# A change to a kernel

A Trainium2 kernel in Tile. Each change is traced through the code before it is run; then its result is given, and at the end why.

## The inputs

From the reference program:

~~~python
D_MODEL = 1024
BATCH = 1
SEQ = 1024
DEPTH = 1
DEC_BATCH = 8
DEC_SEQ = 8
PAST_LEN = 4096
PAGE_SIZE = 128
N_HEADS = 8
N_KV_HEADS = 2
HEAD_DIM = 64
GQA_GROUP = N_HEADS // N_KV_HEADS
WINDOW = 128
ATTN_WIDTH = N_HEADS * HEAD_DIM
KV_WIDTH = N_KV_HEADS * HEAD_DIM
SCALE = HEAD_DIM ** -0.5
HG_HEADS = 4
HG_DK = 128
HG_DV = 128
HG_KEY_WIDTH = HG_HEADS * HG_DK
HG_WIDTH = HG_HEADS * HG_DV
HG_CHUNK = 64
MIX_WIDTH = ATTN_WIDTH + HG_WIDTH
IN_SPLITS = [ATTN_WIDTH, KV_WIDTH, KV_WIDTH, HG_KEY_WIDTH, HG_KEY_WIDTH, HG_WIDTH, HG_WIDTH]
IN_WIDTH = sum(IN_SPLITS)
D_FF = 2816
EPS = 1e-6
kernel_name = "hymba_swa_sink_hgrn2_macaron_step"
_drawn_inputs = setup_inputs
def setup_inputs(seed: int = 0) -> dict:
    key = jax.random.key(seed)
    ks = jax.random.split(key, 24)
    f32 = jnp.float32
    win_buf = min(WINDOW, PAST_LEN)
    def nrm(k, shape, scale):
        return jax.random.normal(k, shape, f32) * scale
    def gain(k, shape):
        return 1.0 + 0.02 * jax.random.normal(k, shape, f32)
    return {
        "x_prompt": nrm(ks[0], (BATCH, SEQ, D_MODEL), 1.0),
        "x_sample": nrm(ks[1], (DEC_BATCH, DEC_SEQ, D_MODEL), 1.0),
        "cache_k_win": nrm(ks[2], (DEPTH, DEC_BATCH, win_buf, N_KV_HEADS, HEAD_DIM), 1.0),
        "cache_v_win": nrm(ks[3], (DEPTH, DEC_BATCH, win_buf, N_KV_HEADS, HEAD_DIM), 1.0),
        "state_hgrn": nrm(ks[4], (DEPTH, DEC_BATCH, HG_HEADS, HG_DK, HG_DV), 0.5),
        "w_in": nrm(ks[5], (DEPTH, D_MODEL, IN_WIDTH), D_MODEL ** -0.5),
        "b_in": nrm(ks[6], (DEPTH, IN_WIDTH), 0.02),
        "attn_sinks": nrm(ks[7], (DEPTH, N_HEADS), 0.5),
        "attn_out_norm": gain(ks[8], (DEPTH, ATTN_WIDTH)),
        "hg_lb_logits": nrm(ks[9], (DEPTH + 1, HG_KEY_WIDTH), 0.1),
        "hg_out_norm": gain(ks[10], (DEPTH, HG_DV)),
        "w_out": nrm(ks[11], (DEPTH, MIX_WIDTH, D_MODEL), MIX_WIDTH ** -0.5),
        "ffn1_w_gu": nrm(ks[12], (DEPTH, D_MODEL, 2 * D_FF), D_MODEL ** -0.5),
        "ffn1_w_down": nrm(ks[13], (DEPTH, D_FF, D_MODEL), D_FF ** -0.5),
        "ffn2_w_gu": nrm(ks[14], (DEPTH, D_MODEL, 2 * D_FF), D_MODEL ** -0.5),
        "ffn2_w_down": nrm(ks[15], (DEPTH, D_FF, D_MODEL), D_FF ** -0.5),
        "norm_ffn1_pre": gain(ks[16], (DEPTH, D_MODEL)),
        "norm_ffn1_post": gain(ks[17], (DEPTH, D_MODEL)),
        "norm_mix_pre": gain(ks[18], (DEPTH, D_MODEL)),
        "norm_mix_post": gain(ks[19], (DEPTH, D_MODEL)),
        "norm_ffn2_pre": gain(ks[20], (DEPTH, D_MODEL)),
        "norm_ffn2_post": gain(ks[21], (DEPTH, D_MODEL)),
    }
def setup_inputs(seed=0):
    import zlib
    import numpy as np
    out = dict(_drawn_inputs(seed))
    spreads = {}
    factors = {'attn_sinks': 8.0,
     'attn_out_norm': 18.904,
     'hg_out_norm': 26.673,
     'norm_ffn1_pre': 3.224,
     'norm_ffn1_post': 4.64,
     'norm_mix_post': 11.33,
     'norm_ffn2_pre': 20.51,
     'norm_ffn2_post': 34.126}
    for name, (base, spread) in spreads.items():
        noise = np.random.default_rng([zlib.crc32(name.encode()), seed]).standard_normal(out[name].shape)
        drawn = base * np.exp(spread * noise) if base else spread * noise
        out[name] = __import__('jax').numpy.asarray(drawn.astype(out[name].dtype))
    for name, factor in factors.items():
        out[name] = (out[name] * factor).astype(out[name].dtype)
    return out
~~~

## The kernel

This version passes the check below. Parts that the changes do not touch are left out, as marked.

~~~python
from contextlib import ExitStack, nullcontext
import concourse.bass as bass
import concourse.tile as tile
from concourse import mybir
from concourse._compat import with_exitstack
from concourse.masks import make_identity
F32 = mybir.dt.float32
F32R = mybir.dt.float32r
I32 = mybir.dt.int32
U8 = mybir.dt.uint8
BF16 = mybir.dt.bfloat16
AF = mybir.ActivationFunctionType
# ... lines 13 to 15 left out
P = 128
D = 1024
KC = D // P
DFF = 2816
NJ = DFF // P
NK = NJ // 2
WIDTH = [320, 384, 384]
BLK0 = [0, 2, 5]
NPB = [2, 3, 3]
NS = 64
EPS = 1e-6
NEG = -1e30
RS = -(3 / 256) ** (1 / 15)
MAGIC = -553590190
C_F1POST, C_MPRE, C_MPOST, C_F2PRE, C_F2POST, C_BIN, C_LB, C_HGN, C_AON = (
    0, 8, 16, 24, 32, 40, 62, 70, 71)
NROWS = 75
Z_K, Z_V, Z_HQ, Z_HF, Z_HI, Z_HG = 4, 5, 6, 10, 14, 18
# ... lines 34 to 39 stand in the diff
    nc = tc.nc
    V, S, G, PE = nc.vector, nc.scalar, nc.gpsimd, nc.tensor
    cp = ctx.enter_context(tc.tile_pool(name="cp", bufs=1))
    pp = ctx.enter_context(tc.tile_pool(name="pp", bufs=1))
    ps = ctx.enter_context(tc.tile_pool(name="ps", bufs=1, space=PSUM))
    dr = ctx.enter_context(tc.tile_pool(name="dr", bufs=1, space=DRAM))
    cnt = [0]
    def uid(s):
        cnt[0] += 1
        return f"{s}_{cnt[0]}"
    def mmbank(s="mm"):
        return ps.tile([P, 512], F32, tag="mm", bufs=4, name=uid(s))
    def axbank(s="ax"):
        return ps.tile([P, 512], F32, tag="ax", bufs=4, name=uid(s))
    def hslot(n):
# ... lines 55 to 58 left out
    class Ahead:
        def __init__(self, loads, n=2):
            self.loads, self.ready, self.n = list(loads), [], n
        def fill(self, n=None):
            while self.loads and len(self.ready) < (self.n if n is None else n):
                self.ready.append(self.loads.pop(0)())
        def next(self):
            self.fill(1)
            t = self.ready.pop(0)
            self.fill()
# ... lines 69 to 83 left out
    def need(name):
        st = streams.pop(name, None)
        if st is not None:
            for _ in st[0]:
                pass
    mhalf = cp.tile([P, 8], F32, name="mhalf")
    V.memset(mhalf, -0.5)
    ident = cp.tile([P, P], F32, name="ident")
    make_identity(nc, ident)
    ones = cp.tile([P, P], F32, name="ones")
    V.memset(ones, 1.0)
    junk = cp.tile([P, 512], BF16, name="junk")
    omean = cp.tile([P, P], F32, name="omean")
    V.memset(omean, 1.0 / D)
    S.activation(junk[:, :P], ones, AF.Silu)
    cols = cp.tile([P, NROWS], F32, name="cols")
# ... lines 100 to 106 stand in the diff
    lmask = {h: cp.tile([P, 32], U8, name=f"lm{h}") for h in LEVELS[2:]}
    ident32 = cp.tile([P, 32], F32, name="ident32")
    lb = cp.tile([P, 4], F32, name="lb")
    omlb = cp.tile([P, 4], F32, name="omlb")
    def gains():
        nc.sync.dma_start(cols, A["cols"])
        V.tensor_scalar(halfpost[:, 0:8], cols[:, C_F1POST:C_F1POST + 8], 0.5, None, op0=ALU.mult)
        V.tensor_scalar(halfpost[:, 8:16], cols[:, C_F2POST:C_F2POST + 8], 0.5, None, op0=ALU.mult)
# ... lines 115 to 125 stand in the diff
        G.iota(col, pattern=[[1, P]], base=0, channel_multiplier=0)
        G.iota(row, pattern=[[0, P]], base=0, channel_multiplier=1)
        s5 = tmp[:, 3, 0:32]
        V.tensor_scalar(s5, row[:, 0:32], 31, None, op0=ALU.bitwise_and)
        V.tensor_tensor(x[:, 0:32], col[:, 0:32], s5, op=ALU.bitwise_xor)
        V.tensor_copy(tf[:, 1, 0:32], s5)
        V.tensor_copy(tf[:, 1, 32:64], col[:, 0:32])
        V.tensor_tensor(tf[:, 0, 0:32], tf[:, 1, 32:64], tf[:, 1, 0:32], op=ALU.is_gt)
        V.tensor_tensor(ident32, tf[:, 1, 32:64], tf[:, 1, 0:32], op=ALU.is_equal)
        for i, h in enumerate(LEVELS[2:]):
            V.tensor_scalar(tmp[:, 3, 32:64], x[:, 0:32], 4 - i, None, op0=ALU.logical_shift_right)
            V.tensor_copy(tf[:, 1, 64:96], tmp[:, 3, 32:64])
            V.scalar_tensor_tensor(lmask[h], tf[:, 1, 64:96], 1.0, tf[:, 0, 0:32],
                                   op0=ALU.is_equal, op1=ALU.mult)
# ... lines 140 to 145 left out
        G.iota(tm2[:, 0], pattern=[[1, 136]], base=0, channel_multiplier=0)
        V.tensor_copy(tf2[:, 0], tm2[:, 0])
        G.iota(tm2[:, 1, 0:1], pattern=[[0, 1]], base=0, channel_multiplier=1)
# ... lines 149 to 151 left out
        V.tensor_scalar(tf2[:, 2], tf2[:, 0], tf2[:, 1, 0:1], NEG, op0=ALU.is_lt, op1=ALU.mult)
        V.tensor_scalar(tf2[:, 3], tf2[:, 0], tf2[:, 1, 1:2], NEG, op0=ALU.is_gt, op1=ALU.mult)
        V.tensor_tensor(smask, tf2[:, 2], tf2[:, 3], op=ALU.add)
        e = cp.tile([P, 3, 4], F32, name="lbe")
# ... lines 156 to 159 left out
        with tc.issue_after(f1.copied):
            S.activation(e[:, 0:2], e[:, 0:2], AF.Exp)
# ... lines 162 to 165 left out
    def rsqrt(y, x, wk):
        t, q = wk
# ... lines 168 to 179 left out
    def root(y, x):
        G.tensor_tensor(y, x, mhalf[:y.shape[0], :y.shape[-1]], op=ALU.pow)
# ... lines 182 to 184 left out
    def split(hi, lo, src, lo_eng=None):
        made['S'] = S.copy(hi, src).ins
        (lo_eng or V).tensor_tensor(lo, src, hi.bitcast(F32), op=ALU.subtract)
    def load_w(src, pool, tag, bufs, shape=(P, KC, P)):
        raw = rawslot(shape)
        nc.sync.dma_start(raw, src)
# ... lines 191 to 198 left out
    def mm3(out, a, b, first, last, resume=False):
        PE.matmul(out, a[0], b[0], start=first, stop=False, skip_group_check=resume)
        PE.matmul(out, a[0], b[1], start=False, stop=False, skip_group_check=resume)
        return PE.matmul(out, a[1], b[0], start=False, stop=last, skip_group_check=resume).ins
# ... lines 203 to 207 left out
    def proj_tok(banks, wt, h, n, ks):
        for i, bank in enumerate(banks):
            r = rows_of(n, i)
            for k2, k in enumerate(ks):
# ... lines 212 to 218 left out
    def tmp2(name, shape=(P, 512)):
        return pp.tile(list(shape), F32, tag="t2", bufs=8, name=uid(name))
    def mean_root(ss, dst=None):
        w = ss.shape[-1]
        bank = axbank("rb")
        y = tmp2("rt")[:, :w]
        x = bank[:, :w]
        made = PE.matmul(x, omean, ss, start=True, stop=True)
        t = tmp2("mt")[:, :w]
        V.tensor_scalar(y.bitcast(I32), x.bitcast(I32), -0.5, float(MAGIC), op0=ALU.mult, op1=ALU.add)
        S.activation(t, y, AF.Square)
        V.tensor_tensor(t, x, t, op=ALU.mult)
        V.scalar_tensor_tensor(y, t, -3.0 * RS ** 2, y, op0=ALU.add, op1=ALU.mult)
        S.activation(t, y, AF.Square)
        V.tensor_tensor(t, x, t, op=ALU.mult)
        q = tmp2("mq")[:, :w]
        V.scalar_tensor_tensor(q, t, -40.0 / 3 * RS ** 6, t, op0=ALU.add, op1=ALU.mult)
        end = V.scalar_tensor_tensor(x if dst is None else dst, q, 80.0 * RS ** 12, y, op0=ALU.add, op1=ALU.mult)
        return made, x, end
    def sum_squares(E, ss, sq, d):
        if d == 1:
            return V.scalar_tensor_tensor(ss, ss, EPS * D / P, sq, op0=ALU.add, op1=ALU.add)
        return E.tensor_tensor(ss, ss, sq, op=ALU.add)
    def bcast_steps(part, w, out, add=None):
        ss = tmp2("ss")
        for d in range(KC):
            if d == 0:
                S.activation(ss[:, :w], part(d), AF.Square)
                continue
            sq = tmp2("sq")
            S.activation(sq[:, :w], part(d), AF.Square)
            sum_squares(G if add else V, ss[:, :w], sq[:, :w], d)
# ... lines 251 to 256 left out
        rb = mean_root(ss[:, :w])[1]
        yield
        yield
        out.append(rb)
        yield
    def post_t(y, xsrc, gpost, xdst=None):
# ... lines 263 to 267 left out
        for d in range(KC):
            xt = tmp2("xt")
# ... lines 270 to 272 left out
            G.tensor_tensor(part(d), part(d), xt[:, :w], op=ALU.add)
            if d % 2:
                yield
        if xdst is not None:
            for hf in range(2):
                nc.sync.dma_start(xdst[:, 4 * hf:4 * hf + 4], y[hf][:, :, :w])
    def pre_t(y, gpre, h):
# ... lines 280 to 285 left out
        for d in range(KC):
            t = tmp2("ht")
# ... lines 288 to 290 left out
            split(hi, lo, t[:, :w], G)
            if d % 2:
                yield
    def row_rms(n, y, blocks, sm, dst=None):
# ... lines 295 to 297 left out
        for i in blocks:
            r = rows_of(n, i)
            for hf in range(2):
                sq = S.activation(junk[:r], y[hf][:r, i], AF.Square, scale=D ** -0.5,
                                  accum_out=sm[:r, 0, 4 * hf + i:4 * hf + i + 1])
            if dst is not None:
# ... lines 304 to 309 left out
    def gain_row(ap, scale, hf):
        g = tmp2("gb")
        nc.scalar.dma_start(g, ap[0:1, hf * 512:hf * 512 + 512].partition_broadcast(P))
        if scale is not None:
            V.tensor_scalar(g, g, scale, None, op0=ALU.mult)
        return g
    def half_n(y, hf, sm, gpost, scale):
        for i in range(3):
            S.activation(junk, y[hf][:, i], AF.Square, scale=D ** -0.5,
                         accum_out=sm[:, 0, 4 * hf + i:4 * hf + i + 1])
        g = gain_row(gpost, scale, hf)
# ... lines 321 to 324 left out
    def post_n(n, y, sm, xsrc, xdst=None):
        def load(i):
            t = [tmp2("xt") for _ in range(2)]
# ... lines 328 to 333 left out
        for i in range(3):
            if i:
                xt = load(i)
            for hf in range(2):
                cs = slice(hf * 512, hf * 512 + 512)
                t = y[hf][:, i]
                V.scalar_tensor_tensor(t, t, sm[:, 1, i:i + 1], xt[hf], op0=ALU.mult, op1=ALU.add)
                if xdst is not None:
                    nc.sync.dma_start(xdst[i * P:(i + 1) * P, cs], t)
            yield
    def pre_n(n, y, gpre, h, dst):
        w = WIDTH[n]
        sm = small()
# ... lines 347 to 351 left out
        for i in range(3):
            r = rows_of(n, i)
            for hf in range(2):
                t = y[hf][:r, i]
                if hf:
                    S.activation(t, t, AF.Copy, scale=sm[:r, 1, i:i + 1])
# ... lines 358 to 362 left out
        for d in range(KC):
            bank = axbank("tr")
            for i in range(3):
                r = rows_of(n, i)
                PE.transpose(bank[:, i * P:i * P + r], y[d // 4][:r, i, (d % 4) * P:(d % 4) * P + P],
                             ident[:r, :r])
            hi, lo = hcol(h[n], d, w)
            g = gpre[:, d:d + 1]
            S.activation(hi, bank[:, :w], AF.Copy, scale=g)
# ... lines 372 to 374 left out
    def factor(SF, m, src):
        new = (lambda: hslot(1)) if m in (1, 2, 4, 5) else (lambda: big(F32R))
        hi, lo = SF[m] = new(), new()
        S.copy(hi, src)
        yield
        V.tensor_tensor(lo, src, hi.bitcast(F32), op=ALU.subtract)
# ... lines 381 to 395 left out
    def pre_s(n, y, gpre, part, SF, dst=None):
        sm = small()
        row_rms(n, y, [0, 1, 2], sm, dst)
        yield
        for i in range(3):
            for hf in range(2):
                t = y[hf][:, i]
                if hf:
                    S.activation(t, t, AF.Copy, scale=sm[:, 1, i:i + 1])
# ... lines 405 to 428 left out
        V.tensor_tensor(s1, a21, a22, op=ALU.add)
        yield
        V.tensor_tensor(s2, s1, a11, op=ALU.subtract)
        yield from factor(SF, 6, s2)
        V.tensor_tensor(a21, a11, a21, op=ALU.subtract)
        yield from factor(SF, 5, s1)
        V.tensor_tensor(a12, a12, s2, op=ALU.subtract)
# ... lines 436 to 471 left out
    def pre_first(x, gpre, h, raws, wts):
        w = WIDTH[0]
        spare = axbank()
        for _ in range(WARM):
# ... lines 476 to 494 left out
                order(e, (V if e == "V" else G).tensor_tensor(lo[:, ks], raw[:, ks], hi[:, ks].bitcast(F32),
                                                              op=ALU.subtract))
# ... lines 497 to 502 left out
                order("V", V.scalar_tensor_tensor(lo, x_part(d), g, hi.bitcast(F32), op0=ALU.mult, op1=ALU.subtract))
# ... lines 504 to 506 left out
                    last["PE"] = mm3(bank[:, :w], (tiles[n][0][:, k, :], tiles[n][1][:, k, :]), hcol(h[0], k, w),
                                     k == 0, k == KC - 1)
        ss = tmp2("ss")[:, :w]
# ... lines 510 to 517 left out
        banks = [[mmbank(), mmbank()], [mmbank(), mmbank()], [axbank(), axbank()]]
# ... lines 519 to 553 left out
    CHAIN = {1: ("X", True, False), 6: ("X", False, False), 7: ("X", False, False), 4: ("X", False, True),
# ... lines 555 to 557 left out
    def make_ffn(wgu, wdn, h, tag):
# ... lines 559 to 564 left out
        halves = {7: 0, 4: 1} if tag == 1 else {}
# ... lines 566 to 607 left out
        def factor(u, m):
# ... lines 609 to 617 left out
            if m == 6:
                comb("t1", b12, b11)
                src = comb("t2", b22, sm_["t1"])
            elif m == 7:
                src = comb("t3", b22, b12)
            elif m == 4:
                src = comb("t4", b21, sm_["t2"])
            else:
                src = {1: b11, 2: b21, 3: b22, 5: sm_.get("t1"), 8: b12}[m]
# ... lines 627 to 634 left out
        def product(u, m):
            c, first, last = CHAIN[m]
# ... lines 637 to 698 left out
                hi = pp.tile([P, 512], F32R, tag="t2", bufs=8, name=uid("fh"))
# ... lines 700 to 716 left out
        def begin(units):
# ... lines 718 to 726 left out
            for i, (kind, u, m) in enumerate(st):
                if kind == "p" and m in (1, 2, 6, 5, 7):
                    f.todo.append((i, u, m))
# ... lines 730 to 733 left out
        def prepare(i):
            while f.todo and f.todo[0][0] <= i + AHEAD:
                _, u, m = f.todo.pop(0)
                factor(u, m)
        def up(hooks={}):
            for i, (kind, u, m) in enumerate(f.steps):
# ... lines 740 to 758 left out
        def begin_down():
# ... lines 760 to 768 left out
            W[0].fill()
            AC[0].fill()
        def down(last=None):
# ... lines 772 to 776 left out
            for hf in range(2):
                banks = [mmbank() for _ in range(4)]
                for kp in range(NK):
                    wt = W[0].next()
                    if hf == 0:
                        kept.append(AC[0].next())
                    a = kept[kp]
                    if last is not None and hf == 1 and kp == NK - 1:
                        last()
                    for i, bank in enumerate(banks):
                        cs = slice(i * P, (i + 1) * P)
                        for k in range(2):
                            mm3(bank[:, :w], (wt[0][:, k, cs], wt[1][:, k, cs]), (a[:, k, 1], a[:, k, 0]),
                                kp == 0 and k == 0, kp == NK - 1 and k == 1)
                        if kp == NK - 1:
                            S.copy(y[hf][:, i, :w], bank[:, :w])
# ... lines 793 to 797 left out
        def begin_pair(ms, inner):
            def weight(m, ks):
                n, k0 = len(ks), ks[0]
                if m in halves:
                    hi, lo = [pp.tile([P, 2, 512], F32R, tag="wsp", bufs=8, name=uid("w")) for _ in range(2)]
                    nc.sync.dma_start(hi[:, :n].bitcast(F32), FH[:, k0:k0 + n, halves[m]])
                    nc.sync.dma_start(lo[:, :n].bitcast(F32), FB[:, k0:k0 + n, {7: 0, 4: 2}[m]])
                    return hi, lo
                raw = rawslot((P, 2, 512))
                if m in (1, 2, 3):
                    r, half = (k0 if m == 1 else k0 + NK), m == 3
                    nc.sync.dma_start(raw[:, :n], wdn[r * P:(r + n) * P, half * 512:half * 512 + 512].rearrange(
                        "(k p) m -> p k m", p=P))
                else:
                    nc.sync.dma_start(raw[:, :n], FB[:, k0:k0 + n, {7: 0, 5: 1, 4: 2, 6: 3}[m]])
                hi, lo = [pp.tile([P, 2, 512], F32R, tag="wsp", bufs=8, name=uid("w")) for _ in range(2)]
                split(hi[:, :n], lo[:, :n], raw[:, :n])
                return hi, lo
            def act(m, ks):
                n, k0 = len(ks), ks[0]
# ... lines 818 to 822 left out
                nc.sync.dma_start(raw[:, :n], FA[:, k0:k0 + n, SLOT[m]])
# ... lines 824 to 827 left out
            W[ms].fill()
            AC[ms].fill()
        def put(m, i, bank):
# ... lines 831 to 833 left out
            if m == 1:
                S.copy(y1[0][:, i], bank)
            elif m == 6:
                V.tensor_tensor(y1[1][:, i], bank, y1[0][:, i], op=ALU.add)
                G.tensor_copy(y2[0][:, i], y1[1][:, i])
            elif m == 2:
                add(y1[0])
            elif m == 5:
                S.copy(y2[1][:, i], bank)
# ... lines 843 to 845 left out
            elif m == 7:
                add(y2[0])
                G.tensor_tensor(y2[1][:, i], y2[1][:, i], y2[0][:, i], op=ALU.add)
            else:
                add(y2[0])
        def pair(ms, inner=True, each=None, last=None, late=1):
            if ms not in W:
                begin_pair(ms, inner)
            for m in ms:
                if m in (1, 6, 5):
                    for n in {1: (1,), 6: (1, 2), 5: (2,)}[m]:
                        f.ys.setdefault(n, []).append(big(F32, (P, 3, 512)))
                banks = [mmbank() for _ in range(3)]
                cut = len(GROUPS) - (late if m == ms[-1] else 1)
                for gs in [GROUPS[g:g + 1] for g in range(cut)] + [GROUPS[cut:]]:
                    end = gs[-1][-1] == NK - 1
                    if end and m == ms[-1] and last is not None:
                        last()
                    ops, behind = [], None
                    for i, bank in enumerate(banks):
                        ts = slice(i * P, (i + 1) * P)
                        for g, ks in enumerate(gs):
                            if i == 0:
                                ops.append((W[ms].next(), AC[ms].next()))
                            wt, a = ops[g]
                            for k2, k in enumerate(ks):
# ... lines 872 to 874 left out
                        behind = mm if end and each is not None and m == ms[-1] else None
                        if end:
                            put(m, i, bank)
                            if m == ms[-1] and each is not None:
                                each(i)
                    for _ in gs:
# ... lines 881 to 892 left out
    def mixing(tp, h):
        w_in, w_out = A["w_in"], A["w_out"][0]
        def t2(shape=(P, 512)):
            return tmp2("t2", shape)
# ... lines 897 to 899 left out
        of = tmp2("own", (P, 4, 32))
        G.memset(of, 1.0)
        G.affine_select(of, of, pattern=[[-8, 4], [1, 32]], compare_op=ALU.is_ge, fill=0.0, base=0,
                        channel_multiplier=0)
        G.affine_select(of, of, pattern=[[8, 4], [-1, 32]], compare_op=ALU.is_ge, fill=0.0, base=7,
                        channel_multiplier=0)
        G.tensor_copy(own, of)
        Z, KX, VN, MT, M = {}, {}, {}, {}, {}
        state = [None]
        def bias(c):
# ... lines 910 to 912 left out
        def w_in_units(n):
# ... lines 914 to 916 left out
            def tr(c, dst):
# ... lines 918 to 922 left out
                V.tensor_scalar(dst, bank[:, :w], bias(c), None, op0=ALU.add)
                tick()
            kx = KX[n] = tp.tile([P, 512], F32, tag="kx", bufs=2, name=uid("kx"))
            vn = VN[n] = tp.tile([P, 4, P], F32, tag="vn", bufs=2, name=uid("vn"))
            if n:
                q0 = P * NPB[n - 1]
                G.tensor_copy(kx[:, :P], KX[n - 1][:, q0:q0 + P])
                G.tensor_copy(vn[:, 0], VN[n - 1][:, NPB[n - 1]])
            tr(Z_K, kx[:, P:P + w])
            vt = t2()
# ... lines 933 to 936 left out
            bank = axbank("vT")
            for i in range(nb):
                r = rows_of(n, i)
                PE.transpose(bank[:r, i * P:(i + 1) * P], vt[:, i * P:i * P + r], ident)
            for i in range(nb):
                r = rows_of(n, i)
                S.copy(vn[:r, 1 + i], bank[:r, i * P:(i + 1) * P])
# ... lines 944 to 955 left out
            z["hq"] = big()
            for a in range(4):
                tr(Z_HQ + a, z["hq"][:, a, :w])
            S.activation(z["hq"][:, :, :w], z["hq"][:, :, :w], AF.Silu)
            hv = z["v"] = big(F32, (P, 3, 512))
            banks = [mmbank() for _ in range(nb)]
            for kk in range(4):
                wt = load_w(A["w_val"][kk].rearrange("p (k m) -> p k m", k=2), pp, "wsp", 8, (P, 2, 512))
                proj_tok(banks, wt, h[n], n, (2 * kk, 2 * kk + 1))
                tick()
                tick()
            for i in range(nb):
                r = rows_of(n, i)
                V.tensor_tensor(hv[:r, i], banks[i][:r], bhi[:r], op=ALU.add)
# ... lines 970 to 974 left out
        def put_mix(n, half, sl, src):
            hi, lo = MT[n][0][half], MT[n][1][half]
            S.copy(hi[:, :, sl], src)
            V.tensor_tensor(lo[:, :, sl], src, hi[:, :, sl].bitcast(F32), op=ALU.subtract)
        def finish_attn(n, o, r, sl):
            sm = small()
            S.activation(junk[:r], o[:r], AF.Square, accum_out=sm[:r, 0, 0:1])
            V.tensor_scalar(sm[:r, 0, 0:1], sm[:r, 0, 0:1], 1.0 / 512, EPS, op0=ALU.mult, op1=ALU.add)
            rsqrt(sm[:r, 1, 0:1], sm[:r, 0, 0:1], (sm[:r, 2, 0:1], sm[:r, 3, 0:1]))
            V.tensor_scalar(o[:r], o[:r], sm[:r, 1, 0:1], None, op0=ALU.mult)
            yield
            yield
            b4 = axbank("oT").rearrange("p (c t) -> p c t", c=4)
            for c in range(4):
                PE.transpose(b4[:, c, :r], o[:r, c * P:(c + 1) * P], ident[:r, :r])
            m = t2((P, 4, P))
            V.tensor_tensor(m[:, :, :r], b4[:, :, :r],
                            cols[:, C_AON:C_AON + 4].unsqueeze(2).to_broadcast([P, 4, r]), op=ALU.mult)
            put_mix(n, 0, sl, m[:, :, :r])
            yield
# ... lines 995 to 1059 stand in the diff
                PE.transpose(tb[:, m * P:(m + 1) * P], of_[:, m * P:(m + 1) * P], ident)
            o = t2()
            V.tensor_tensor(o.rearrange("p (g m d) -> p m g d", g=2, m=4),
                            tb.rearrange("p (m g d) -> p m g d", m=4, g=2),
                            mx[:, 3].rearrange("p (g m) -> p m g", g=2).unsqueeze(3).to_broadcast([P, 4, 2, 64]),
                            op=ALU.mult)
            yield from finish_attn(n, o, P, slice(b * P, (b + 1) * P))
        def intra(n, res):
            z, w, pw = Z[n], WIDTH[n], NPB[n] * P
            K, Q, f = [z[i] for i in ("k", "hq", "f")]
            pool_d = big()
            D = pool_d.rearrange("p a t -> p (a t)")
            At = big(F32, (P, 3, 4, P))
            G.memset(At, 0.0)
            C = tp.tile([P, 3, 4, 32], F32, tag="cm", bufs=1, name=uid("cm"))
            Ds, off = [f[:, :, :w]], 0
            for h in (1, 2, 4, 8, 16, 32, 64):
                nx = (w if h <= 4 else pw) // (2 * h)
                Dv = Ds[-1][:, :, :2 * nx].rearrange("p a (x e) -> p a x e", e=2)
                Ds.append(D[:, off:off + 4 * nx].rearrange("p (a x) -> p a x", a=4))
                G.tensor_tensor(Ds[-1], Dv[:, :, :, 0], Dv[:, :, :, 1], op=ALU.mult)
                off += 4 * nx
            def parts(h):
                return [(P, slice(0, 3))] if n else [(P, slice(0, 2))] + ([(NS, slice(2, 3))] if h <= 4 else [])
            def blocks(s, h):
                b5 = axbank(s)[:, :384].rearrange("p (b a t) -> p b a t", b=3, a=4)
                for r, bs in parts(h):
                    for b in range(bs.start, bs.stop):
                        for a in range(4):
                            for i in range(r // 32):
                                cs = slice(b * P + 32 * i, b * P + 32 * i + 32)
                                PE.matmul(b5[32 * i:32 * i + 32, b, a], K[:, a, cs], Q[:, a, cs],
# ... lines 1092 to 1094 left out
            for r, bs in parts(1):
# ... lines 1096 to 1099 left out
            for h in reversed(LEVELS):
                if h <= 16:
                    b5 = blocks("lv", h)
                    for r, bs in parts(h):
# ... lines 1104 to 1107 left out
                        if (r, h) in ((NS, 4), (P, 16)):
                            for i in range(r // 32):
                                ds = slice(32 * i, 32 * i + 32)
                                G.tensor_copy(At[ds, bs, :, ds], C[ds, bs])
                else:
                    per = 3 if h == 32 else 2
                    for b0 in range(0, NPB[n], per):
                        bs = range(b0, min(b0 + per, NPB[n]))
                        b4 = axbank(f"l{h}")[:, :per * 4 * h].rearrange("p (b a t) -> p b a t", b=per, a=4)
                        for b in bs:
                            for a in range(4):
                                for c in range(0, P, 2 * h):
                                    t = b * P + c
                                    PE.matmul(b4[c:c + h, b - b0, a], K[:, a, t:t + h],
                                              Q[:, a, t + h:t + 2 * h], start=True, stop=True)
                        for c in range(0, P, 2 * h):
                            S.copy(At[c:c + h, b0:bs[-1] + 1, :, c + h:c + 2 * h], b4[c:c + h, :len(bs)])
# ... lines 1125 to 1130 left out
                for xs in [slice(0, 1), slice(1, nx)] if h == 64 else [slice(0, nx)]:
                    G.tensor_tensor(Kv[:, :, xs, :h], Kv[:, :, xs, :h],
# ... lines 1133 to 1137 left out
        def finish_hgrn(n, bank, r, c0):
            sm = small()
            o = t2((P, 4, P))
            b4 = bank.rearrange("p (a t) -> p a t", a=4)
            for a in range(4):
                S.activation(o[:r, a], b4[:r, a], AF.Square, accum_out=sm[:r, 0, a:a + 1])
# ... lines 1144 to 1148 left out
            tb = axbank("hT").rearrange("p (a t) -> p a t", a=4)
            for a in range(4):
                PE.transpose(tb[:, a, :r], o[:r, a], ident[:r, :r])
            m = t2((P, 4, P))
            V.tensor_tensor(m[:, :, :r], tb[:, :, :r], Z[n]["g"][:, :, c0:c0 + r], op=ALU.mult)
            put_mix(n, 1, slice(c0, c0 + r), m[:, :, :r])
            yield
        def hgrn_block(n, b):
            z = Z[n]
            c0 = b * P
            first = state[0] is None
            if first:
# ... lines 1161 to 1163 left out
            cs = slice(c0, c0 + P)
            tb = axbank("kT").rearrange("p (a t) -> p a t", a=4)
            for a in range(4):
                PE.transpose(tb[:, a], K[:, a, cs], ident)
            kn = t2((P, 4, P))
            S.copy(kn, tb)
# ... lines 1170 to 1172 left out
            ob = axbank("av")
            for a in range(4):
                PE.matmul(ob[:, a * P:(a + 1) * P], At[:, b, a], z["v"][:, b, a * P:(a + 1) * P],
                          start=True, stop=first)
                if not first:
                    PE.matmul(ob[:, a * P:(a + 1) * P], Q[:, a, cs], st[:, a], start=False, stop=True)
            yield
            ub = axbank("u").rearrange("p (a t) -> p a t", a=4)
            for a in range(4):
                PE.matmul(ub[:, a], kn[:, a], z["v"][:, b, a * P:(a + 1) * P], start=True, stop=True)
            if first:
# ... lines 1184 to 1188 left out
            yield from finish_hgrn(n, ob, P, c0)
        def sample_attn():
            n = 0
            zq, kx, vn = Z[n]["q"], KX[n], VN[n]
            def cached(src, hb):
                t = tmp2("kv", (P, 4, P))
                nc.sync.dma_start(t, A[src][0, 4 * hb:4 * hb + 4].rearrange("b w g d -> w b (g d)"))
                return t
            vsc = dr.tile([NS, P], F32, name="vsc")
            nc.sync.dma_start(vsc, vn[:NS, 3])
            vnew = tmp2("vnew", (P, 512))
            vnew2 = tmp2("vnew", (P, 512))
# ... lines 1201 to 1206 left out
            V.tensor_copy(keys[:, :, P:], kx[:, P + 256:P + 320].rearrange("p (b t) -> p b t", b=8))
            qs = t2((P, 8, 4, 8))
            V.tensor_copy(qs.rearrange("p b m t -> p m b t"),
                          zq[:, :, 256:320].rearrange("p m (b t) -> p m b t", b=8))
            yield
            osc = dr.tile([4, P, 64], F32, name="osc")
            for hb in range(2):
                vc = cached("cache_v_win", hb)
                for g in range(2):
                    bank = axbank("ssc")
                    for i in range(4):
                        PE.matmul(bank[32 * i:32 * i + 32, :136],
                                  qs[64 * g:64 * g + 64, 4 * hb + i].rearrange("p m t -> p (m t)"),
                                  keys[64 * g:64 * g + 64, 4 * hb + i], start=True, stop=True)
                    p = t2((P, 136))
                    sm = small()
                    V.tensor_tensor_reduce(out=p, in0=bank[:, :136], in1=smask, op0=ALU.add, op1=ALU.max,
                                           scale=1.0, scalar=NEG, accum_out=sm[:, 0, 0:1])
# ... lines 1225 to 1228 left out
                    S.activation(sm[:, 0, 2:3], sm[:, 0, 2:3], AF.Exp)
                    S.activation(p, p, AF.Exp, bias=sm[:, 0, 3:4], scale=0.125, accum_out=sm[:, 1, 0:1])
# ... lines 1231 to 1233 left out
                    bank = axbank("spT")
                    PE.transpose(bank[:, :P], p[:, :P], ident)
                    PE.transpose(bank[:8, P:2 * P], p[:, P:136], ident)
                    pT = t2((P, 2, P))
                    V.tensor_copy(pT[:, 0], bank[:, :P])
                    V.tensor_copy(pT[:8, 1], bank[:8, P:2 * P])
                    yield
                    ob = axbank("spv")
                    for i in range(4):
                        PE.matmul(ob[32 * i:32 * i + 32, :64], pT[:, 0, 32 * i:32 * i + 32],
                                  vc[:, i, g * 64:g * 64 + 64], start=True, stop=False, skip_group_check=True)
                    for i in range(4):
                        c = i * P + g * 64
                        PE.matmul(ob[32 * i:32 * i + 32, :64], pT[:8, 1, 32 * i:32 * i + 32],
                                  vnb[hb][:8, c:c + 64], start=False, stop=True, skip_group_check=True)
                    o = t2((P, 64))
                    V.tensor_scalar(o, ob[:, :64], sm[:, 1, 2:3], None, op0=ALU.mult)
                    nc.sync.dma_start(osc[2 * g + hb], o)
                    yield
            o = t2()
# ... lines 1254 to 1259 left out
            yield from finish_attn(n, o, NS, slice(256, 320))
        def sample_hgrn():
# ... lines 1262 to 1265 left out
            tb = axbank("skT").rearrange("p (a t) -> p a t", a=4)
            for a in range(4):
                PE.transpose(tb[:r, a], K[:, a], ident)
            kn = t2((P, 4, P))
            V.tensor_copy(kn[:r], tb[:r])
            ob = axbank("sav")
            for a in range(4):
                st = big(F32, (P, 8, P))
                nc.sync.dma_start(st, A["state_hgrn"][0][:, a].rearrange("b k v -> k b v"))
                qm = t2((P, 2, 4, 32))
                G.tensor_tensor(qm, Q[:, a].rearrange("p (f t) -> p f t", f=2).unsqueeze(2).to_broadcast(
                    [P, 2, 4, 32]), own.unsqueeze(1).to_broadcast([P, 2, 4, 32]), op=ALU.mult)
                vb = t2((P, 4, P))
                V.tensor_tensor(vb[:r], z["v"][:r, 2, a * P:(a + 1) * P].unsqueeze(1).to_broadcast([r, 4, P]),
                                seqm.unsqueeze(2).to_broadcast([r, 4, P]), op=ALU.mult)
                yield
                sr = [slice(32 * hf, 32 * hf + 32) for hf in range(2)]
                for hf in range(2):
                    PE.matmul(ob[sr[hf], a * P:(a + 1) * P], At[:r, a, sr[hf]], z["v"][:r, 2, a * P:(a + 1) * P],
                              start=True, stop=False, skip_group_check=True)
                for b in range(4):
                    for hf in range(2):
                        PE.matmul(ob[sr[hf], a * P:(a + 1) * P], qm[:, hf, b], st[:, 4 * hf + b], start=False,
                                  stop=b == 3, skip_group_check=True)
                G.tensor_tensor(st, st, D[:, a].unsqueeze(2).to_broadcast([P, 8, P]), op=ALU.mult)
                yield
                for hf in range(2):
                    ub = axbank("su").rearrange("p (b t) -> p b t", b=4)
                    PE.matmul(ub, kn[sr[hf], a], vb[sr[hf]], start=True, stop=True)
# ... lines 1295 to 1298 left out
            yield from finish_hgrn(n, ob, r, c0)
        def kv_out(n):
            kx, vn = KX[n], VN[n]
            if n == 0:
                nc.sync.dma_start(O[8], kx[:, P + 256:P + 256 + NS])
                nc.sync.dma_start(O[9], vn[:NS, 3])
            else:
                nc.sync.dma_start(O[2], kx[:, P + 256:P + 256 + P])
                nc.sync.dma_start(O[3], vn[:, 3])
# ... lines 1308 to 1319 left out
        def mixer(n):
            MT[n] = new_h(n)
            at = [attn_block(n, b) for b in range(NPB[n])]
            M[n] = {}
            hg = [intra(n, M[n])] + [hgrn_block(n, b) for b in range(NPB[n])]
            if n == 0:
                at = at + [sample_attn(), kv_out(0)]
                hg = hg + [sample_hgrn()]
            if n == 2:
                at.append(kv_out(2))
            yield from both(chain(*hg), chain(*at))
            if n == 2:
                nc.sync.dma_start(O[4][0, 0].rearrange("h k v -> k h v"), state[0])
        def w_out_units(n, ys, sums):
# ... lines 1334 to 1350 left out
            for hf in range(2):
                banks = [mmbank() for _ in range(3)]
# ... lines 1353 to 1358 left out
                for i in range(3):
                    S.activation(junk, banks[i], AF.Square, scale=D ** -0.5,
                                 accum_out=sm[:, 0, 4 * hf + i:4 * hf + i + 1])
# ... lines 1362 to 1374 left out
    first = [k + h * NK for k in range(HEAD1) for h in range(2)]
# ... lines 1376 to 1384 left out
    for j, banks in zip(first, unit0):
# ... lines 1386 to 1392 left out
        for i, src in ((5, "cache_k_win"), (6, "cache_v_win")):
# ... lines 1394 to 1406 left out
    with tc.tile_pool(name="f1", bufs=1) as tp:
# ... lines 1408 to 1434 left out
    with tc.tile_pool(name="mx", bufs=1) as tp:
# ... lines 1436 to 1471 left out
        sm = tail["sm"] = small()
# ... lines 1473 to 1487 left out
        y, sm = f2.ys[2], small()
# ... lines 1489 to 1492 left out
        V.tensor_scalar(x, sm[:, 0, 0:1], 1.0 / D, tail["sm"][:, 1, i:i + 1], op0=ALU.mult, op1=ALU.add)
        root(sm[:, 1, 0:1], x)
        t0 = 384 + i * P
        for hf, src in ((0, yg), (1, y[1][:, i])):
            V.scalar_tensor_tensor(src, src, sm[:, 1, 0:1], tail["x"][hf][:, i], op0=ALU.mult, op1=ALU.add)
            (nc.scalar if hf else nc.sync).dma_start(O[0][t0:t0 + P, hf * 512:hf * 512 + 512], src)
    with tc.tile_pool(name="f2", bufs=1) as tp:
# ... lines 1500 to 1508 left out
        y, sm = f2.ys[1], small()
# ... lines 1510 to 1551 left out
def kernel(**inputs):
# ... lines 1553 to 1560 left out
    for i, shape in enumerate(_OUTS):
        O.append(nc.dram_tensor(f"out_{i}_dram", shape, F32, kind="ExternalOutput").ap())
# ... lines 1563 to 1566 left out
~~~

## The check

Each version is built for the chip and then run in the instruction-level simulator with its race detector on. The run must end, and the outputs must be finite and agree with the reference within bounds. A version can fail by a data race, a semaphore race, a deadlock, NaN or inf, wrong values, a read of memory that it has not written, or a refusal by the build. The simulator fills memory that was never written with NaN and refuses most reads of bytes that still belong to an earlier tile. Tile gives a tile its slot at its first write; tiles of one tag take their slots in the order in which the code first writes them, while other ready work may be reordered; a deadlock over slots is found when the kernel is built.

## Change 1, to the kernel above

~~~diff
--- before.py
+++ after.py
@@ -34,6 +34,7 @@
 LEVELS = [64, 32, 16, 8, 4, 2, 1]
 NRAW = 3
 WARM = 12
+PLACE = ((0, 0, 1), (1, 0, 0))
 P1 = 1.0
 @with_exitstack
 def tile_step(ctx: ExitStack, tc: tile.TileContext, A: dict, O: list):
@@ -100,7 +101,7 @@
     f1pre = cp.tile([P, KC], F32, name="f1pre")
     halfpost = cp.tile([P, 16], F32, name="halfpost")
     sinkb = cp.tile([P, 8], F32, name="sinkb")
-    amask = cp.tile([P, 256], F32, name="amask")
+    amask = cp.tile([P, 192], F32, name="amask")
     smask = cp.tile([P, 136], F32, name="smask")
     ssink = cp.tile([P, 2], F32, name="ssink")
     seqm = cp.tile([NS, 4], F32, name="seqm")
@@ -115,11 +116,14 @@
     def mix_consts():
         nc.sync.dma_start(sinkb, A["attn_sinks"].partition_broadcast(P))
         nc.sync.dma_start(ssink, A["sample_sinks"])
-        V.memset(amask, 0.0)
-        G.affine_select(amask, amask, pattern=[[1, 256]], compare_op=ALU.is_ge, fill=NEG,
+        band = tmp2("band", (P, 256))
+        V.memset(band, 0.0)
+        G.affine_select(band, band, pattern=[[1, 256]], compare_op=ALU.is_ge, fill=NEG,
                         base=0, channel_multiplier=-1)
-        G.affine_select(amask, amask, pattern=[[-1, 256]], compare_op=ALU.is_ge, fill=NEG,
+        G.affine_select(band, band, pattern=[[-1, 256]], compare_op=ALU.is_ge, fill=NEG,
                         base=P, channel_multiplier=1)
+        V.tensor_copy(amask[0:64], band[0:64, 0:192])
+        V.tensor_copy(amask[64:P], band[64:P, 64:256])
         tmp = pp.tile([P, 8, P], I32, tag="big", bufs=12, name="mtmp")
         tf = pp.tile([P, 8, P], F32, tag="big", bufs=12, name="mtmpf")
         col, row, x = tmp[:, 0], tmp[:, 1], tmp[:, 2]
@@ -995,65 +999,87 @@
         def attn_block(n, b):
             zq, kx, vn = Z[n]["q"], KX[n], VN[n]
             first = n == 0 and b == 0
-            nk = 1 if first else 2
-            k0 = P if first else b * P
-            wk = nk * P
-            mask = amask[:, P:] if first else amask
             sm, mx = small(), small()
-            ob = None
+            of_ = t2()
+            halves = (0, 1)
             def of(x, pr):
                 return x.rearrange("p (g r i) -> p g r i", g=2, r=2)[:, :, pr]
+            def cols_of(hq):
+                return slice((128, 64)[hq] if first else 0, 192)
+            def rows(par):
+                return slice(64 * par, 64 * par + 64)
             for pr in range(2):
-                pt, banks = [], [axbank("sc") for _ in range(2)]
+                pt, banks = [], [axbank("sc")[:, :384].rearrange("p (i c) -> p i c", i=2) for _ in range(2)]
                 for i in range(2):
-                    for g in range(2):
-                        PE.matmul(banks[g][:, i * 256:i * 256 + wk],
-                                  zq[64 * g:64 * g + 64, 2 * pr + i, b * P:(b + 1) * P],
-                                  kx[64 * g:64 * g + 64, k0:k0 + wk], start=True, stop=True)
+                    for hq in halves:
+                        cs = cols_of(hq)
+                        k0 = b * P + 64 * hq
+                        for g in range(2):
+                            PE.matmul(banks[g][rows(hq), i, cs],
+                                      zq[rows(g), 2 * pr + i, b * P + 64 * hq:b * P + 64 * hq + 64],
+                                      kx[rows(g), k0 + cs.start:k0 + cs.stop], start=True, stop=True)
+                parts = [(rows(hq), cols_of(hq)) for hq in halves] if first else [(slice(0, P), slice(0, 192))]
                 for g in range(2):
-                    p = t2((P, 2, 256))
-                    pt.append(p)
+                    pad = t2()
+                    p = pad[:, 64:448].rearrange("p (i c) -> p i c", i=2)
+                    pt.append((p, pad))
+                    G.memset(pad[rows(0), 448:], 0.0)
+                    G.memset(pad[rows(1), :64], 0.0)
                     for i in range(2):
                         hd = 4 * g + 2 * pr + i
-                        V.tensor_tensor_reduce(out=p[:, i, :wk], in0=banks[g][:, i * 256:i * 256 + wk], in1=mask,
-                                               op0=ALU.add, op1=ALU.max, scale=1.0, scalar=NEG,
-                                               accum_out=mx[:, 0, hd:hd + 1])
+                        for rs, cs in parts:
+                            V.tensor_tensor_reduce(out=p[rs, i, cs], in0=banks[g][rs, i, cs], in1=amask[rs, cs],
+                                                   op0=ALU.add, op1=ALU.max, scale=1.0, scalar=NEG,
+                                                   accum_out=mx[rs, 0, hd:hd + 1])
                 V.scalar_tensor_tensor(of(sm[:, 0], pr), of(mx[:, 0], pr), 0.125, of(sinkb, pr),
                                        op0=ALU.mult, op1=ALU.max)
                 V.tensor_scalar(of(sm[:, 1], pr), of(sm[:, 0], pr), -1.0, None, op0=ALU.mult)
                 for g in range(2):
                     for i in range(2):
                         hd = 4 * g + 2 * pr + i
-                        S.activation(pt[g][:, i, :wk], pt[g][:, i, :wk], AF.Exp, bias=sm[:, 1, hd:hd + 1],
-                                     scale=0.125, accum_out=mx[:, 1, hd:hd + 1])
+                        for rs, cs in parts:
+                            S.activation(pt[g][0][rs, i, cs], pt[g][0][rs, i, cs], AF.Exp, bias=sm[rs, 1, hd:hd + 1],
+                                         scale=0.125, accum_out=mx[rs, 1, hd:hd + 1])
                 V.tensor_tensor(of(sm[:, 2], pr), of(sinkb, pr), of(sm[:, 0], pr), op=ALU.subtract)
                 S.activation(of(sm[:, 2], pr), of(sm[:, 2], pr), AF.Exp)
                 yield
                 yield
-                pT = []
+                pT, tb2 = [], [axbank("pT").rearrange("p (g i s q) -> p g i s q", g=2, i=2, s=2) for _ in range(2)]
                 for g in range(2):
-                    bank = axbank("pT")
-                    for kb in range(nk):
-                        for i in range(2):
-                            PE.transpose(bank[:, (kb * 2 + i) * P:(kb * 2 + i + 1) * P],
-                                         pt[g][:, i, kb * P:(kb + 1) * P], ident)
-                    t = t2()
-                    (S.copy if g else V.tensor_copy)(t[:, :2 * wk], bank[:, :2 * wk])
+                    for i in range(2):
+                        for slot, at in ((0, (0, 64)), (1, (128, -64))):
+                            for hq in halves:
+                                if not first or at[hq] >= cols_of(hq).start:
+                                    c = 64 + 192 * i + at[hq]
+                                    PE.transpose(tb2[hq][:, g, i, slot], pt[g][1][rows(hq), c:c + P],
+                                                 ident[rows(hq), rows(hq)])
+                for hq in halves:
+                    t = t2((P, 2, 2, 2, 64))
+                    ss = slice(1 - hq, 2 - hq) if first else slice(0, 2)
+                    (S.copy if hq else V.tensor_copy)(t[:, :, :, ss], tb2[hq][:, :, :, ss])
                     pT.append(t)
                 yield
-                if ob is None:
-                    ob = axbank("pv")
-                for kb in range(nk):
-                    vb = b + kb + (1 if first else 0)
+                ob = [axbank("pv")[:, :256].rearrange("p (i h q) -> p i h q", i=2, h=2) for _ in range(2)]
+                for turn in (((0, 0), (0, 1)), ((0, 2), (1, 0)), ((1, 1), (1, 2))):
                     for g in range(2):
-                        PE.matmul(ob[64 * g:64 * g + 64, pr * 256:pr * 256 + 256], vn[:, vb, 64 * g:64 * g + 64],
-                                  pT[g][:, kb * 256:kb * 256 + 256], start=kb == 0, stop=kb == nk - 1)
+                        for par, (hq, blk) in enumerate(turn):
+                            if 64 * blk >= cols_of(hq).start:
+                                alone = (hq, blk) in ((0, 1), (1, 1))
+                                PE.matmul(ob[par][rows(g), :, hq], vn[rows(par), b + (blk + hq) // 2, rows(g)],
+                                          pT[hq][rows(par), g, :, PLACE[hq][blk]],
+                                          start=alone or first or blk == 0, stop=alone or blk == 2)
+                src = of_[:, pr * 256:pr * 256 + 256].rearrange("p (i h q) -> p i h q", i=2, h=2)
+                if first:
+                    S.copy(src[:, :, 0], ob[0][:, :, 0])
+                    V.tensor_copy(src[:, :, 1], ob[0][:, :, 1])
+                    V.tensor_tensor(src[:, :, 1], ob[1][:, :, 1], src[:, :, 1], op=ALU.add)
+                else:
+                    S.copy(src, ob[0])
+                    V.tensor_tensor(src, ob[1], src, op=ALU.add)
                 if pr:
                     yield
             V.tensor_tensor(mx[:, 2], mx[:, 1], sm[:, 2], op=ALU.add)
             V.reciprocal(mx[:, 3], mx[:, 2])
-            of_ = t2()
-            S.copy(of_, ob)
             yield
             tb = axbank("pvT")
             for m in range(4):
~~~

### Trace

1. Hunks in order.
- `PLACE = ((0, 0, 1), (1, 0, 0))`: slot lookup.
- `amask` shrinks from 256 to 192 columns.
- `mix_consts`: the band is built in a `t2` tile, and two VectorE copies fill `amask`.
- `attn_block`: scores per 64-query half, padded `t2` tiles, transposes into `tb2[hq]`, two `pv` banks per `pr`, `of_` allocated early. Tags `t2` (8 slots) and `ax` (4 banks).

2. Mask. `band[p, c]` is 0 for p <= c <= p+128. Rows 0:64 take columns 0:192. Rows 64:128 take 64:256, so local column c is band column c+64. The scores use `k0 = b * P + 64 * hq`, so half 1 starts 64 keys later, which matches. Row 63 needs up to column 191, row 64 needs 64..192, row 127 needs 127..255: all covered. Both copies keep input and output on the same partitions.

3. Score matmuls. The output `banks[g][rows(hq), i, cs]` lies within 384 columns. `g` selects the row tile and also the bank, so row tiles never share a bank. `hq` is a column tile on separate quadrants. Every matmul has start and stop. The largest key index is b=2, hq=1: 256+64+192 = 512, the width of `kx`. For `first`, hq=0 reads `kx` 128:192 and hq=1 reads 64+64=128 to 256, so the unwritten `kx[:, :P]` of n=0 is avoided. The reduces and Exps use the same `parts`, and the two halves together write all 128 rows of `mx`.

4. Transpose reads, ordinary block. In `pad`, i=0 occupies 64:256 and i=1 occupies 256:448.
- slot 0, hq 0: c = 64, 256; local keys 0:128.
- slot 0, hq 1: c = 128, 320; local 64:192, ending at 448.
- slot 1, hq 0: c = 192, 384; the second ends at 512 and reads rows 0:64 of 448:512, written by `G.memset(pad[rows(0), 448:], 0.0)`.
- slot 1, hq 1: c = 0, 192; the first reads rows 64:128 of 0:64, written by `G.memset(pad[rows(1), :64], 0.0)`.
Every byte read has a writer. `tb2[hq]` holds 2·2·2·64 = 512 columns, and the row tile `hq` picks the bank. Input and `ident[rows(hq), rows(hq)]` start on the same partition.

5. Transpose reads, `first` block. The condition is `at[hq] >= cols_of(hq).start`.
- hq 0, start 128: only slot 1 (at=128) runs. For i=1, c = 64+192+128 = 384 reads 384:512: 384:448 is local 128:192, written, and the rest is the memset.
- For i=0, c = 64+128 = 192 reads `pad[0:64, 192:320]`. Columns 192:256 are i=0 local 128:192, written. Columns 256:320 are i=1 local 0:64.
- Who writes `pad[0:64, 256:320]` in this block? The reduce and the Exp write `p[rs, i, cs]` with cs = 128:192 for rows 0:64, that is 192:256 and 384:448. The memset on rows 0:64 covers 448:512. Nothing writes 256:320 under this tile.
- hq 1, start 64: slot 0 runs, c = 128 and 320, local 64:192, written. Slot 1 (at=-64) is skipped.
So at n=0, b=0, pr=0, g=0, i=0 the transpose reads 64 × 64 elements this tile never wrote. The `t2` tag has rotated through its 8 slots throughout the first FFN and `w_in_units`, mostly with wide tiles, so those bytes belong to an earlier tile, and the simulator refuses that read. Were the bytes fresh instead, NaN would land in partitions 64:128 of `tb2[0]`; those partitions are copied to `pT[0]` but not used by a matmul in `first` (step 6).

6. PV mapping. Key chunk `blk` of half `hq` sits at absolute chunk blk+hq, so V block `b + (blk + hq) // 2` and partition half (blk+hq)%2 must equal `par`.
- Turn 1: (0,0) par 0, (0,1) par 1, both slot 0.
- Turn 2: (0,2) par 0, slot 1 lower half = local 128:192. (1,0) par 1, slot 1 upper half = local 0:64.
- Turn 3: (1,1) par 0, slot 0 lower = local 64:128. (1,2) par 1, slot 0 upper = local 128:192.
All agree with `PLACE`. The largest V block is 2+1 = 3 < 4. In `first`, (0,2), (1,1) and (1,2) run, all on `vn[:, 1]`, and read only slots copied by `ss`.

7. PSUM flags. `ob[0]`: h=0 opens at (0,0), closes at (0,2), and only then (1,1) starts h=1 with a `first_mm` that clears bits, not data. `ob[1]`: (0,1) is alone, then (1,0) opens h=1 and (1,2) adds. The Trainium skill ("PSUM — Partial Sum Buffer") puts the zero region at bank × written quadrants, so the g=0 and g=1 groups are independent. Row tile `par` picks the bank. In `first`, (0,2) and (1,2) have start and stop, and `ob[1][:, :, 0]` is never read, thanks to the separate branch. Each `tensor_tensor` has one PSUM input.

8. Layout of `of_`. Columns are (pr, i, hq, q) = m·128 + query with m = 2·pr+i, as the old `ob` held them. Rows are g·64+d. The later transposes see the same arrangement.

9. Slots. Per `pr`, the attention stream takes 2 `sc`, 2 `pT`, 2 `pv` banks of `ax`, each pair released before the next is needed. `pv` is no longer held across `pr`. The HGRN stream holds `av` or `sav` across yields, and `sav` plus `su` plus two attention banks is 4. In `t2`, `of_` is first written after the pr=0 PV matmuls and lives alongside 2 pads and 2 `pT`: 5 of 8, leaving 3 for HGRN (`kn`, `qm`, `vb`, or `kn`, `o`, `m`). The pads are now first written by GpSimd memsets. The interleave in `both` and `tick` is left out, so a slot cycle cannot be traced; the counts shown fit.

10. Operand legality. The transposes are 64-partition fp32 inputs with a 128 × 64 output. The matmul outputs `ob[par][rows(g), :, hq]` are two runs of 64 columns in one bank. The memsets touch SBUF only. `cp` shrinks by 256 bytes per partition. No printed operand breaks an engine rule.

11. Weighing. The read in step 5 happens on every schedule, at the first attention block: `pt[g][1][rows(hq), c:c + P]` with c=192 covers columns 256:320 of rows 0:64, which no line writes when `first` holds. A slot deadlock or builder refusal would come earlier but does not follow from the printed lines. The forecast is a refused read of memory that the tile has not written.

Verdict before the run: it reads memory that it has not written, or goes out of bounds (chance of passing: 7 in 100).

### Result

The version passed the check. It also gave the right result on a Trainium2 chip.

## Why change 1 passed

A near version read memory that it had not written, or went out of bounds:

~~~text
RuntimeError: Attempt to read data for psum tensor pT_1077_7491 (id: 164) accessed memory that's potentially conflicting with
  - rb_854_6063 (line 54, id: 127)
  - sc_1062_7305 (line 54, id: 161)
~~~

From that version to this one:

~~~diff
--- before.py
+++ after.py
@@ -1056,5 +1056,6 @@
                 for hq in halves:
                     t = t2((P, 2, 2, 2, 64))
-                    (S.copy if hq else V.tensor_copy)(t, tb2[hq])
+                    ss = slice(1 - hq, 2 - hq) if first else slice(0, 2)
+                    (S.copy if hq else V.tensor_copy)(t[:, :, :, ss], tb2[hq][:, :, :, ss])
                     pT.append(t)
                 yield
~~~

The weak place is the `first` block, where `if not first or at[hq] >= cols_of(hq).start` skips transposes. Only slot 1 of `tb2[0]` and slot 0 of `tb2[1]` are written, 256 of 512 columns each. `ss = slice(1 - hq, 2 - hq) if first else slice(0, 2)` limits the evacuation to those slots, and the three PV matmuls that run for each `pr` and `g`, (0,2), (1,1), (1,2), read `PLACE` slots 1, 0, 0.

The near version copied all of `tb2[hq]`. Its message names a `pT` PSUM tile against `rb_854_6063` and `sc_1062_7305`, likely earlier holders of that `ax` bank; it does not say which `hq`. The deciding rule comes from the check and this message: a copy out of PSUM over bytes still owned by an earlier tile is refused. On a chip that copy would likely be harmless, since no matmul reads the skipped slot (not run).

One unwritten read remains: the transpose at c = 192 covers `pad[0:64, 256:320]`. The run did not refuse it, although the check's stated rule suggests it would; nothing printed says why. The values are dead: a transpose sends input columns 256:320 to partitions 64:128, and (0,2) reads `rows(par)` with par 0. The chip run gave the right result.

The trace in hindsight. Step 5 went wrong. Its count holds: no line writes `pad[0:64, 256:320]` when `first` holds. The false part is "the simulator refuses that read". It concluded from the check's rule alone that this TensorE transpose read of a partly written SBUF tile would be refused, and step 11 treated the refusal as near certain. The printed code cannot show how the checker treats that read. It does show that the values never reach an output: step 5 itself noted they are "not used by a matmul in `first`", since `pT[hq][rows(par), g, :, PLACE[hq][blk]]` takes only partitions 0:64 of `pT[0]`. That rules out wrong values but not a refusal: the near version's extra copy was of dead values too, and it was refused. Only an uncertain refusal stood against a pass, so 7 in 100 was too low.

No step compared `ss` with the slots that the transposes write; step 6 matched it only against the later matmul reads. That comparison is the one the near version failed. The other counts recheck as correct.

To carry over. When an edge-case branch skips some writes into a PSUM tile, check that the copy out is sliced to exactly the written slots. When a transpose's input overruns into unwritten SBUF columns, follow those columns to their output partitions; if nothing consumes them, the values never reach an output, but whether the read itself, or a copy of its result, is refused is a separate question, to be rated as possible, not certain.
